# A change to a kernel

A Trainium2 kernel in Tile. Each change is traced through the code before it is run; then its result is given, and at the end why.

## The inputs

From the reference program:

~~~python
D_MODEL = 1024
BATCH = 1
SEQ = 256
DEPTH = 1
SB_HEADS = 8
SB_HEAD_DIM = 64
SB_WIDTH = SB_HEADS * SB_HEAD_DIM
SB_BLOCK = 128
GLA_HEADS = 4
GLA_DK = 64
GLA_DV = 128
GLA_KW = GLA_HEADS * GLA_DK
GLA_VW = GLA_HEADS * GLA_DV
GLA_RANK = 16
GLA_TAU = 16.0
GLA_CHUNK = 64
D_FF = 2816
CONV_WIDTH = 3
EPS = 1e-6
IN_SIZES = (SB_WIDTH, SB_WIDTH, SB_WIDTH,
            GLA_KW, GLA_KW, GLA_VW, GLA_VW,
            GLA_RANK,
            D_MODEL, D_MODEL)
IN_TOTAL = sum(IN_SIZES)
D_POOL = D_MODEL // 2
POOL_WINDOWS = (2, 4, 8, 16)
N_POOL_GROUPS = len(POOL_WINDOWS)
POOL_GROUP_DIM = D_POOL // N_POOL_GROUPS
V_HEAD_DIM = 64
N_HEADS = (D_MODEL // 2) // V_HEAD_DIM
D_ATTN = N_HEADS * V_HEAD_DIM
D_MIX = D_POOL + D_ATTN
QK_NOPE_DIM = 64
QK_ROPE_DIM = 32
QK_DIM = QK_NOPE_DIM + QK_ROPE_DIM
Q_LORA_RANK = D_MODEL // 4
KV_LORA_RANK = D_MODEL // 8
ROPE_THETA = 10000.0
Q_BLOCK = 128
D_IN_PROJ = D_POOL + Q_LORA_RANK + KV_LORA_RANK + QK_ROPE_DIM
N_EXPERTS = 32
def setup_inputs(seed=0):
    out = dict(first_inputs(seed))
    for name, value in second_inputs(seed + 1).items():
        if name != "x":
            out[name + "_2"] = value
    return out
def setup_inputs(seed=0):
    import zlib
    import numpy as np
    out = dict(_drawn_inputs(seed))
    spreads = {}
    factors = {'b_gate': 2.955, 'conv_b': 3.005, 'b_gate_up_2': 8.0, 'b_down_2': 8.0, 'b_router_2': 3.091}
    for name, (base, spread) in spreads.items():
        noise = np.random.default_rng([zlib.crc32(name.encode()), seed]).standard_normal(out[name].shape)
        drawn = base * np.exp(spread * noise) if base else spread * noise
        out[name] = __import__('jax').numpy.asarray(drawn.astype(out[name].dtype))
    for name, factor in factors.items():
        out[name] = (out[name] * factor).astype(out[name].dtype)
    return out
~~~

## The kernel

This version passes the check below. Parts that the changes do not touch are left out, as marked.

~~~python
from contextlib import ExitStack
import numpy as np
import concourse.bass as bass
import concourse.tile as tile
from concourse import mybir
F32 = mybir.dt.float32
F32R = mybir.dt.float32r
BF16 = mybir.dt.bfloat16
I32 = mybir.dt.int32
U32 = mybir.dt.uint32
AF = mybir.ActivationFunctionType
OP = mybir.AluOpType
AX = mybir.AxisListType
PSUM = bass.MemoryType.PSUM
PE = mybir.EngineType.PE
P = 128
T = 256
D = 1024
DC = 8
NF = 22
NE = 32
CAP = 64
EPS = 1e-6
NEG = -1.0e30
RING_A = 3
RING_B = 2
RING_C = 5
RING = RING_A + RING_B + RING_C
QSCALE = 96.0 ** -0.5
ALPHA = 1.702
LIMIT = 7.0
VEC = {}
_n = 0
for _name, _w in (("norm_mix", 8), ("b_gate", 16), ("gla_norm", 4), ("norm_ffn", 8), ("conv_w", 66),
                  ("conv_b", 22), ("norm_final", 8), ("attn_norm", 8), ("b_pool", 4), ("pool_scale", 4),
                  ("q_a", 2), ("kv_a", 1), ("out_pool", 4), ("out_attn", 4)):
    VEC[_name] = (_n, _n + _w)
    _n += _w
NVEC = _n
CST = {}
_n = 0
for _name, _w in (("suf", 128), ("ugla", 128), ("sbmask", 128), ("mlamask", 128), ("glamask", 128),
                  ("invcnt", 64), ("rope", 8), ("ksel", 64)):
    CST[_name] = (_n, _n + _w)
    _n += _w
# ... lines 46 to 52 stand in the diff
TWO_PI = 6.283185307179586
MAGIC = 12582912.0
PI_LO = 3.1415925
TWO_PI_PARTS = (6.28125, 0.0019350051879882812, 3.0199159795074593e-07)
W_IN_ORDER = (("gqk", 1536), ("gv", 2048), ("sbq", 0), ("sbk", 512), ("sbv", 1024), ("gr", 2560),
              ("gs0", 3088), ("gs1", 3600), ("gg0", 4112), ("gg1", 4624))
def constants():
    i = np.arange(P)
    c = np.zeros((P, NCST), np.float32)
# ... lines 62 to 64 left out
    put("suf", np.where(i[:, None] >= i[None, :], -1.0, 0.0))
    same = (i[:, None] // 64) == (i[None, :] // 64)
    put("ugla", np.where(same & (i[:, None] <= i[None, :]), 1.0 / 16.0, 0.0))
    put("sbmask", np.where(i[:, None] < i[None, :], 0.0, NEG))
    put("mlamask", np.where(i[None, :] <= i[:, None], 0.0, NEG))
    put("glamask", np.where(same & (i[:, None] <= i[None, :]), 1.0, 0.0))
    t = np.arange(16)
    put("invcnt", np.concatenate([1.0 / np.minimum(t + 1, w) for w in (2, 4, 8, 16)])[None, :])
    r = np.zeros((P, 8), np.float32)
    half = 16
    inv = (np.float32(10000.0) ** (-np.arange(half, dtype=np.float32) / np.float32(half))).astype(np.float32)
    for p in range(P):
        j = p % 32
        r[p, 0] = inv[j % 16]
        cos = (p // 32) % 2 == 0
        r[p, 1] = -1.0 if cos else 0.0
        r[p, 2] = np.float32(np.pi / 2) if cos else 0.0
        r[p, 3] = 0.0 if cos else (-1.0 if j < 16 else 1.0)
    put("rope", r)
# ... lines 84 to 90 stand in the diff
    return c, d
def layout(inp):
    a = {k: np.asarray(v) for k, v in inp.items()}
    o = {}
    o["xT"] = a["x"][0].T.reshape(DC, P, T).transpose(1, 0, 2)
    col = lambda v: np.asarray(v).reshape(-1, P).T
    vec = np.zeros((P, NVEC), np.float32)
    for name, v in (("norm_mix", a["norm_mix_g"]), ("b_gate", a["b_gate"]), ("gla_norm", a["gla_norm_g"]),
# ... lines 99 to 107 left out
    kp = lambda m: m.reshape(-1, P, m.shape[-1]).transpose(1, 0, 2)
    o["wga"] = kp(w[:, 3072:3088])
    o["win"] = np.stack([kp(w[:, s:s + 512]) for _, s in W_IN_ORDER])
    o["wau"] = a["w_alpha_up"][0]
    o["bal"] = a["b_alpha"]
    o["wbr"] = np.stack([kp(a["w_branch_sb"][0]), kp(a["w_branch_gla"][0])])
    o["wout"] = np.stack([kp(a["w_out"][0][:, s:s + 512]) for s in (0, 512)])
    wf = a["w_ffn_in"][0]
    o["wfi"] = np.stack([kp(np.concatenate([wf[:, b:b + 128] for b in
# ... lines 117 to 121 left out
    o["win2"] = np.stack([kp(np.concatenate([w2[:, 512:896]] + [kr, kr[:, 16:], kr[:, :16]] * 2, 1)), kp(w2[:, :512])])
    wq = a["w_q_b_2"][0].reshape(256, 8, 96)
    o["wq"] = kp(np.concatenate([wq, wq[:, :, 80:96], wq[:, :, 64:80]], 2).reshape(256, 1024))
    wkv = a["w_kv_b_2"][0].reshape(128, 8, 128)
    o["wkv"] = np.concatenate([wkv[:, :, :64].reshape(128, 512), wkv[:, :, 64:].reshape(128, 512)], 1)
    o["wpool"] = a["w_pool_2"][0].transpose(1, 0, 2)
    o["pos"] = a["positions_2"]
    o["wo2"] = kp(a["w_out_2"][0])
    o["gffn"] = col(a["g_ffn_norm_2"])
    o["gfin"] = a["g_final_2"].reshape(1, D)
    o["wr"] = kp(a["w_router_2"][0])
    o["br"] = a["b_router_2"]
    wgu = a["w_gate_up_2"][0].reshape(NE, 2, 4, P, 2, D)
# ... lines 135 to 140 stand in the diff
def build(nc, tc, a, out, dump=lambda name, ap: None, upto=99):
    ctx = ExitStack()
    mm = nc.tensor.matmul
    act = nc.scalar.activation
    vtt = nc.vector.tensor_tensor
    vts = nc.vector.tensor_scalar
    stt = nc.vector.scalar_tensor_tensor
    with ctx:
# ... lines 149 to 156 stand in the diff
        mmp = fenter(tc.tile_pool(name="mm", bufs=4, space=PSUM))
        hl = fenter(tc.tile_pool(name="hl", side="right", bufs=3))
        fc = fenter(tc.tile_pool(name="fc", side="right", bufs=1))
# ... lines 160 to 168 stand in the diff
        def load(pool, name, shape, ap, dt=F32, eng=None):
            t = pool.tile(shape, dt, name=name)
# ... lines 171 to 187 stand in the diff
        xs = ExitStack()
        xp = xs.enter_context(tc.tile_pool(name="xp", side="right", bufs=1))
        xT = xp.tile([P, DC, T], F32, name="xT")
        for c in range(2):
            nc.sync.dma_start(out=xT[:, 4 * c:4 * c + 4, :], in_=a["xT"][:, 4 * c:4 * c + 4, :])
        vecs = load(fc, "vecs", [P, NVEC], a["vecs"])
        cst2 = load(cp, "cst2", [P, NCS2], a["cst2"])
        gf2 = load(cp, "gf2", [P, DC], a["gffn"])
        cst = load(fc, "cst", [P, NCST], a["cst"])
# ... lines 197 to 202 left out
        def const2(name):
            s, e = CS2[name]
            return cst2[:, s:e]
        ident = const2("ident")
        ones = cp.tile([P, P], F32, name="ones")
        nc.vector.memset(ones, 1.0)
        nones = fc.tile([P, P], F32, name="nones")
        nc.vector.memset(nones, -1.0)
        def rstd(ps, n, name):
# ... lines 212 to 214 left out
            vts(u, ps, 1.0 / n, EPS, op0=OP.mult, op1=OP.add)
            act(l, u, AF.Ln)
            act(y, l, AF.Exp, scale=-0.5)
            vtt(l, y, y, op=OP.mult)
            vtt(l, l, u, op=OP.mult)
            vts(l, l, -0.5, 1.5, op0=OP.mult, op1=OP.add)
            vtt(y, y, l, op=OP.mult)
            return y
        def split(src, n, name="", pool=None):
# ... lines 224 to 226 left out
            act(hi, src, AF.Copy)
            vtt(lo, src, hi[:].bitcast(F32), op=OP.subtract)
            return hi, lo
        def split3(src, k, n):
# ... lines 231 to 234 left out
            act(hv, src, AF.Copy)
            vtt(lv, src, hv.bitcast(F32), op=OP.subtract)
            return hv, lv
        def unit_b(ps, hv, lv, xh, xl, nk, start=True, stop=True):
            for k in range(nk):
                mm(ps, hv[:, k, :], xh[:, k, :], start=start and k == 0, stop=False, skip_group_check=True)
                mm(ps, hv[:, k, :], xl[:, k, :], start=False, stop=False, skip_group_check=True)
            for k in range(nk):
                mm(ps, lv[:, k, :], xh[:, k, :], start=False, stop=stop and k == nk - 1, skip_group_check=True)
        def tile_b(w, nk, xh, xl, evac, units=4):
            wv = w[:, :nk * units * 128].rearrange("p (k n) -> p k n", k=nk)
            per = 1024 // (nk * 128)
            ps = None
            hv = lv = None
            for u in range(units):
                if u % per == 0:
                    hv, lv = split3(wv[:, :, u * 128:(u + per) * 128], nk, per * 128)
                if u % 2 == 0:
                    ps = bank(mmp, "mm")
                o = (u % per) * 128
# ... lines 255 to 259 left out
        def tile_a(w, xh, xl, evac):
            wv = w[:].rearrange("p (k n) -> p k n", k=DC)
            ps = [bank(mmp, "mm") for _ in range(2)]
            for u in range(4):
                hv, lv = split3(wv[:, 2 * u:2 * u + 2, :], 2, 512)
                for part in range(3):
                    for kk in range(2):
                        k = 2 * u + kk
                        for tt in range(2):
                            lhs = (xh, xl, xh)[part][:, k, tt * 128:(tt + 1) * 128]
                            mm(ps[tt], lhs, (hv, hv, lv)[part][:, kk, :], start=u == 0 and part == 0 and kk == 0,
                               stop=u == 3 and part == 2 and kk == 1)
# ... lines 272 to 285 left out
        def colsum(sq, nk, ps, start=True, stop=True):
# ... lines 287 to 305 left out
        ap1 = ats.enter_context(tc.tile_pool(name="ap1", side="right", bufs=1))
# ... lines 307 to 313 left out
        for j, (name, _) in enumerate(W_IN_ORDER):
# ... lines 315 to 337 left out
        def ev_cols(dst, j0, scale=None):
# ... lines 339 to 362 left out
        for tt in range(2):
# ... lines 364 to 369 left out
        act(t1, t1, AF.Exp, scale=-1.0)
        act(t1, t1, AF.Ln, bias=1.0)
# ... lines 372 to 389 left out
        vtt(fl(qd), fl(gq), e1, op=OP.mult)
        e2 = s2()
        act(e2, cumf, AF.Exp, scale=-1.0)
        vtt(fl(ki), fl(gk), e2, op=OP.mult)
# ... lines 394 to 398 left out
        vtt(fl(ke), fl(gk), e3, op=OP.mult)
        fill(fillers, 2)
        gm = ap1.tile([P, 1, 128], I32, name="gm")
# ... lines 402 to 405 left out
        for tt in range(2):
# ... lines 407 to 410 left out
        for par in range(2):
            for hh in range(2):
                for tt in range(2):
                    rows = slice(par * 64, par * 64 + 64)
# ... lines 415 to 441 left out
        og = [bank(aux, "aux") for _ in range(2)]
        for par in range(2):
            rows = slice(par * 64, par * 64 + 64)
# ... lines 445 to 468 left out
        act(gl, gl, AF.Exp, scale=-0.5)
# ... lines 470 to 478 left out
        def sb_z(h):
            rows = slice((h % 2) * 64, (h % 2) * 64 + 64)
            z = bank(aux, "aux")
            mm(z[:, 0:256], sbk[rows, h // 2, 0:128], sbq[rows, h // 2, :], start=True, stop=False,
               skip_group_check=True)
            mm(z[:, 256:384], sbk[rows, h // 2, 128:256], sbq[rows, h // 2, 128:256], start=False, stop=False,
               skip_group_check=True)
# ... lines 486 to 502 left out
        def sb_o(h, w, ops):
            o = ops[(h % 2) * 64:(h % 2) * 64 + 64, 0:256]
            mm(o, sbv[:, 0, h * 64:(h + 1) * 64], w[:, 0:256], start=True, stop=False, skip_group_check=True)
            mm(o[:, 128:256], sbv[:, 1, h * 64:(h + 1) * 64], w[:, 256:384], start=False, stop=True,
               skip_group_check=True)
# ... lines 508 to 524 left out
        for i, _ in enumerate(sb()):
            fill(fillers, 2 if i % 3 else 1)
        while fillers:
            fill(fillers, 1)
        dump("osb", sh[:].bitcast(F32))
        table("silu_and_others")
        posi = ap1.tile([P, T], I32, name="posi")
        nc.gpsimd.dma_start(out=posi, in_=a["pos"].to_broadcast([P, T]))
# ... lines 533 to 540 left out
        gts(kk, kk, MAGIC, None, op0=OP.subtract)
        for cpi in TWO_PI_PARTS:
            stt(ang, kk, -cpi, ang, op0=OP.mult, op1=OP.add)
        vts(ang, ang, PI_LO, -PI_LO, op0=OP.min, op1=OP.max)
        act(kk, ang, AF.Abs)
        vts(kk, kk, rope[:, 1:2], rope[:, 2:3], op0=OP.mult, op1=OP.add)
        stt(ang, ang, rope[:, 3:4], kk, op0=OP.mult, op1=OP.add)
        vts(ang, ang, PI_LO, -PI_LO, op0=OP.min, op1=OP.max)
        act(cs, ang, AF.Sin)
        bg2 = fc.tile([P, 16], F32, name="bg2")
        vts(bg2, vec("b_gate", 0, 16), 0.5, None, op0=OP.mult)
# ... lines 552 to 556 left out
        for h in range(4):
            o = gl[:, h % 2, (h // 2) * 256:(h // 2 + 1) * 256]
            stt(o, o, vec("gla_norm", h), gr[:, h, :], op0=OP.mult, op1=OP.mult)
        gow = gl[:].rearrange("p a (b t) -> p b a t", b=2)
        for b in range(2):
            act(gh[:, 2 * b:2 * b + 2, :], gow[:, b, :, :], AF.Copy)
            vtt(glo[:, 2 * b:2 * b + 2, :], gow[:, b, :, :], gh[:, 2 * b:2 * b + 2, :].bitcast(F32), op=OP.subtract)
        dump("ogla", gh.bitcast(F32))
        for g in range(8):
            for q in (g, g + 8):
                act(gates[:, q, :], gates[:, q, :], AF.Tanh, scale=0.5, bias=bg2[:, q:q + 1])
# ... lines 568 to 571 left out
        for c2 in range(4):
            hs = [split3(v[:, :, c2 * 256:(c2 + 1) * 256], 4, 256) for v in wv]
            pb = [bank(mmp, "mm") for _ in range(2)]
            for b, (xa, xb) in enumerate(((sh, sl), (gh, glo))):
# ... lines 576 to 581 left out
            stt(ya, gates[:, c:c + 2, :].rearrange("p k t -> p (k t)"), 1.0, pb[0], op0=OP.add, op1=OP.mult)
            stt(yb, gates[:, 8 + c:10 + c, :].rearrange("p k t -> p (k t)"), 1.0, pb[1], op0=OP.add, op1=OP.mult)
            nc.gpsimd.tensor_tensor(ya, ya, yb, op=OP.add)
            act(yh[:, c:c + 2, :].rearrange("p k t -> p (k t)"), ya, AF.Copy)
            vtt(yl[:, c:c + 2, :].rearrange("p k t -> p (k t)"), ya,
                yh[:, c:c + 2, :].rearrange("p k t -> p (k t)").bitcast(F32), op=OP.subtract)
# ... lines 588 to 592 left out
        def ev_out(t0):
            def f(j, ps):
                c = 4 * t0 + 2 * j
                stt(x1[:, c:c + 2, :].rearrange("p k t -> p (k t)"), ps, 0.5,
                    xT[:, c:c + 2, :].rearrange("p k t -> p (k t)"), op0=OP.mult, op1=OP.add)
                q = tp.tile([P, 2, T], F32, name="t3")
                act(q, x1[:, c:c + 2, :], AF.Square)
                for i in range(2):
                    vts(fg[:, c + i, :], x1[:, c + i, :], vec("norm_ffn", c + i), None, op0=OP.mult)
                act(fh[:, c:c + 2, :], fg[:, c:c + 2, :], AF.Copy)
                vtt(flo[:, c:c + 2, :], fg[:, c:c + 2, :], fh[:, c:c + 2, :].bitcast(F32), op=OP.subtract)
                colsum(q, 2, st[:, :T], start=c == 0, stop=c == 6)
            return f
        for j in range(2):
            run(tile_b(wload(a["wout"][j].rearrange("p k n -> p (k n)")), DC, yh, yl, ev_out(j)))
        dump("x1", x1)
# ... lines 609 to 616 stand in the diff
        apad = [tp.tile([P, T + 2], F32, name="apad%d" % i, bufs=1) for i in range(2)]
        for t in apad:
            nc.vector.memset(t[:, 0:2], 0.0)
        actq = {}
        def ffn_pair(j, hv, lv):
            ps = bank(mmp, "mm")
            unit_b(ps[:, 0:T], hv[0], lv[0], fh, flo, DC)
            unit_b(ps[:, T:2 * T], hv[1], lv[1], fh, flo, DC)
            ap = apad[j % 2]
            vtt(ap[:, 2:T + 2], ps[:, 0:T], rf, op=OP.mult)
            g = tp.tile([P, T], F32, name="ffg")
            vtt(g, ps[:, T:2 * T], rf, op=OP.mult)
            b = tp.tile([P, T], F32, name="ffb")
            nc.gpsimd.tensor_scalar(b, ap[:, 0:T], vec("conv_w", j), vec("conv_b", j), op0=OP.mult, op1=OP.add)
            stt(b, ap[:, 1:T + 1], vec("conv_w", 22 + j), b, op0=OP.mult, op1=OP.add)
            stt(b, ap[:, 2:T + 2], vec("conv_w", 44 + j), b, op0=OP.mult, op1=OP.add)
# ... lines 633 to 636 left out
            act(hi, g, AF.Copy)
            vtt(lo, g, hi[:].bitcast(F32), op=OP.subtract)
            actq[j] = (hi, lo)
        def ffn_out(k, hv, lv, cs=range(8), first=False, last=False):
            hi, lo = actq[k]
            for c in cs:
# ... lines 643 to 645 left out
                mm(o, w1, hi, start=first and c % 2 == 0, stop=False, skip_group_check=True)
                mm(o, w1, lo, start=False, stop=False, skip_group_check=True)
                mm(o, w2, hi, start=False, stop=last, skip_group_check=True)
        wo = {}
        done = 0
        for j in range(11):
# ... lines 652 to 659 left out
            for i in range(2):
                hv, lv = zip(*[split3(wv[:, :, (2 * i + s) * 128:(2 * i + s + 1) * 128], DC, 128) for s in range(2)])
# ... lines 662 to 666 left out
        while done < NF - 2:
# ... lines 668 to 679 left out
        bX = enter(tc.tile_pool(name="bX", side="left", bufs=1))
        bx = ExitStack()
        b2x = bx.enter_context(tc.tile_pool(name="b2x", side="left", bufs=1))
        X = bX.tile([P, DC, T], F32, name="X")
# ... lines 684 to 688 left out
        for c in range(DC):
            hc = h2[:, c, :]
            act(vh[:, c, :], hc, AF.Copy, scale=gfa[:, c:c + 1])
            stt(vl[:, c, :], hc, gfa[:, c:c + 1], vh[:, c, :].bitcast(F32), op0=OP.mult, op1=OP.subtract)
# ... lines 693 to 695 left out
            act(q[:, 1, c % 2, :], hc, AF.Square, scale=vec("norm_final", c))
            if c % 2 == 1:
                q_ = tp.tile([P, 2, T], F32, name="nsa", bufs=2)
                vtt(q_, q[:, :, 0, :], q[:, :, 1, :], op=OP.add)
                mm(st, ones, q_[:].rearrange("p a t -> p (a t)"), start=c == 1, stop=c == DC - 1)
# ... lines 701 to 709 left out
        act(f12(y12), f12(y12), AF.Exp, scale=-0.5)
# ... lines 711 to 720 left out
        b2 = front.enter_context(tc.tile_pool(name="b2", side="right", bufs=1))
# ... lines 722 to 729 left out
        wexp = [eload(i) for i in range(RING_A + RING_B)]
# ... lines 731 to 751 left out
        ra = b2.tile([P, 2, T], F32, name="pt", bufs=2)
        rb = b2.tile([P, 2, T], F32, name="pt", bufs=2)
# ... lines 754 to 756 left out
        act(rb, rb, AF.Exp, scale=-0.5)
# ... lines 758 to 776 left out
        ps = bank(mmp, "mm")
# ... lines 778 to 791 left out
        for tt in range(2):
# ... lines 793 to 854 left out
        def mla_t(pr):
            ps = bank(mmp, "mm")
            for i in range(3):
                nc.tensor.transpose(ps[:, i * 128:(i + 1) * 128], pr[:, i * 128:(i + 1) * 128], ident)
            pt = b2.tile([P, 384], F32, name="pt", bufs=2)
            nc.scalar.copy(pt, ps[:, 0:384])
            return pt
        def mla_o(p, pts):
            ops = bank(mmp, "mm")
            for st_ in range(2):
                for i in range(2):
                    h = 2 * p + i
                    o = ops[i * 64:i * 64 + 64, 128 * st_:256]
                    mm(o, V[:, st_, h * 64:(h + 1) * 64], pts[i][:, 256 * st_:256 + 128 * st_], start=st_ == 0,
                       stop=st_ == 1, skip_group_check=True)
            act(q3[:, p, :], ops[:, 0:T], AF.Square)
            act(mh[:, 4 + p, :], ops[:, 0:T], AF.Copy, scale=vec("out_attn", p))
            stt(ml[:, 4 + p, :], ops[:, 0:T], vec("out_attn", p), mh[:, 4 + p, :].bitcast(F32),
                op0=OP.mult, op1=OP.subtract)
        def heads():
            prs, pts = {}, {}
            for i in range(8 + 4):
# ... lines 877 to 879 left out
                if 0 <= i - 2 < 8:
                    pts[i - 2] = mla_t(prs.pop(i - 2))
                    yield
                if i >= 4 and i % 2 == 0:
                    mla_o((i - 4) // 2, [pts.pop(i - 4), pts.pop(i - 3)])
                    yield
        yb = [[bank(aux, "aux") for _ in range(2)] for _ in range(2)]
        def out_part(half, ys, first):
            for k in range(4):
                kc = 4 * half + k
                hi, lo = split(wo2[half][:, k * 1024:(k + 1) * 1024], 1024)
                for tt in range(2):
                    s_ = slice(tt * 128, (tt + 1) * 128)
                    for nh in range(2):
                        n_ = slice(nh * 512, (nh + 1) * 512)
                        for part in range(3):
                            mm(ys[tt][nh], (mh, ml, mh)[part][:, kc, s_], (hi, hi, lo)[part][:, n_],
                               start=first and k == 0 and part == 0, stop=k == 3 and part == 2, skip_group_check=True)
                    yield
        def residual():
            for tt in range(2):
                for c in range(DC):
                    mm(yb[tt][c // 4][:, (c % 4) * 128:(c % 4 + 1) * 128], X[:, c, tt * 128:(tt + 1) * 128], ident,
                       start=c % 4 == 0, stop=False, skip_group_check=True)
# ... lines 904 to 908 left out
        for _ in hd:
# ... lines 910 to 917 left out
        x2m = bX.tile([P, 2, D], F32, name="X")
        x2 = x2m
        for tt in range(2):
            for nh in range(2):
                nc.scalar.copy(x2[:, tt, nh * 512:(nh + 1) * 512], yb[tt][nh])
        ya = [[bank(aux, "aux") for _ in range(2)] for _ in range(2)]
        op1 = out_part(1, ya, True)
        for _ in range(3):
            next(op1)
        sta = bank(mmp, "mm")
        for tt in range(2):
            for c in range(4):
                mm(sta[:, tt:tt + 1], q3[:, c, tt * 128:(tt + 1) * 128], ones[:, 0:1], start=c == 0, stop=c == 3)
        run(op1)
        rt_ = b2.tile([P, 2], F32, name="rt_")
        vts(rt_, sta[:, 0:2], 1.0 / 512, EPS, op0=OP.mult, op1=OP.add)
        act(rt_, rt_, AF.Ln)
        act(rt_, rt_, AF.Exp, scale=-0.5)
        for tt in range(2):
            for nh in range(2):
                n_ = slice(nh * 512, (nh + 1) * 512)
                stt(x2m[:, tt, n_], ya[tt][nh], rt_[:, tt:tt + 1], x2[:, tt, n_], op0=OP.mult, op1=OP.add)
# ... lines 940 to 952 stand in the diff
            ss = mo.tile([P, 2, 2], F32, name="ss")
            for tt in range(2):
                for nh in range(2):
                    act(junk, src(tt, nh), AF.Square, accum_out=ss[:, tt, nh:nh + 1])
            u = mo.tile([P, 2], F32, name="tr_u")
            l = mo.tile([P, 2], F32, name="tr_l")
            r = mo.tile([P, 2], F32, name=name)
            vtt(u, ss[:, :, 0], ss[:, :, 1], op=OP.add)
            vts(u, u, 1.0 / D, EPS, op0=OP.mult, op1=OP.add)
            act(l, u, AF.Ln)
            act(r, l, AF.Exp, scale=-0.5)
            vtt(l, r, r, op=OP.mult)
            vtt(l, l, u, op=OP.mult)
            vts(l, l, -0.5, 1.5, op0=OP.mult, op1=OP.add)
            vtt(r, r, l, op=OP.mult)
            return r
        hT = rp.tile([P, 2, DC, 128], F32, name="hT")
        lps = bank(pm, "pm")
        for tt in range(2):
            for nh in range(2):
                ps = bank(pm, "pm")
                for j in range(4):
                    nc.tensor.transpose(ps[:, j * 128:(j + 1) * 128],
                                        x2m[:, tt, nh * 512 + j * 128:nh * 512 + (j + 1) * 128], ident)
                o = hT[:, tt, 4 * nh:4 * nh + 4, :].rearrange("p a b -> p (a b)")
                (nc.scalar.copy if nh == 0 else nc.vector.tensor_copy)(o, ps)
        for tt in range(2):
            for c in range(DC):
                mm(lps[:, tt * NE:(tt + 1) * NE], hT[:, tt, c, :], wr[:, c, :], start=c == 0, stop=c == DC - 1)
        y = [[bank(aux, "aux") for _ in range(2)] for _ in range(2)]
        for tt in range(2):
            for nh in range(2):
                mm(y[tt][nh], ident, x2m[:, tt, nh * 512:(nh + 1) * 512], start=True, stop=False, skip_group_check=True)
        rm = token_rstd("rm", lambda tt, nh: x2m[:, tt, nh * 512:(nh + 1) * 512],
                        rp.tile([P, 512], F32, name="junk"))
        lg = rp.tile([P, 2, NE], F32, name="lg")
        for tt in range(2):
            stt(lg[:, tt, :], lps[:, tt * NE:(tt + 1) * NE], rm[:, tt:tt + 1], br, op0=OP.mult, op1=OP.add)
        dump("lg", lg)
        mx = rp.tile([P, 2, 8], F32, name="rmx")
        ix = rp.tile([P, 2, 8], U32, name="rix")
        ixf = rp.tile([P, 2, 4], F32, name="rixf")
        g4 = rp.tile([P, 2, 4], F32, name="g4")
        gs = rp.tile([P, 2], F32, name="gs")
        for tt in range(2):
            nc.vector.max(mx[:, tt, :], lg[:, tt, :])
            nc.vector.max_index(ix[:, tt, :], mx[:, tt, :], lg[:, tt, :])
            vts(g4[:, tt, :], mx[:, tt, 0:4], mx[:, tt, 0:1], None, op0=OP.subtract)
            act(g4[:, tt, :], g4[:, tt, :], AF.Exp, accum_out=gs[:, tt:tt + 1])
        nc.vector.reciprocal(gs, gs)
        nc.vector.tensor_copy(ixf, ix[:, :, 0:4])
        vtt(g4, g4, gs[:].unsqueeze(2).to_broadcast([P, 2, 4]), op=OP.mult)
        oh = rp.tile([P, 8, NE], F32, name="roh")
        og = rp.tile([P, 8, NE], F32, name="rog")
        flat8 = lambda t: t[:].rearrange("p a b -> p (a b)").unsqueeze(2).to_broadcast([P, 8, NE])
        vtt(oh, const2("iota32").unsqueeze(1).to_broadcast([P, 8, NE]), flat8(ixf), op=OP.is_equal)
        vtt(og, oh, flat8(g4), op=OP.mult)
        M = rp.tile([P, 2, NE], F32, name="M")
        G = mo.tile([P, 2, NE], F32, name="G")
        nc.vector.tensor_reduce(M, oh[:].rearrange("p (t k) e -> p t e k", t=2), axis=AX.X, op=OP.add)
        nc.vector.tensor_reduce(G, og[:].rearrange("p (t k) e -> p t e k", t=2), axis=AX.X, op=OP.add)
        ps = bank(pm, "pm")
        uex = const2("uex")
        mm(ps[:, 0:32], uex, M[:, 0, :], start=True, stop=True)
        mm(ps[:, 32:64], ones, M[:, 0, :], start=True, stop=False)
        mm(ps[:, 32:64], uex, M[:, 1, :], start=False, stop=True)
        mm(ps[:, 64:96], ones, M[:, 0, :], start=True, stop=False)
        mm(ps[:, 64:96], ones, M[:, 1, :], start=False, stop=True)
# ... lines 1021 to 1158 stand in the diff
    nc = _bacc.Bacc("TRN2", target_bir_lowering=False, num_devices=1)
    arrays = layout(inputs)
    a = {k: nc.dram_tensor("in_" + k, v.shape, mybir.dt.from_np(v.dtype), kind="ExternalInput").ap()
         for k, v in arrays.items()}
    out = nc.dram_tensor("out_0", (1, T, D), F32, kind="ExternalOutput").ap()
    with tile.TileContext(nc) as tc:
        build(nc, tc, a, out)
    r = _run(nc, [{"in_" + k: v for k, v in arrays.items()}], core_ids=[0])
    return r.results[0]["out_0"]
~~~

## The check

Each version is built for the chip and then run in the instruction-level simulator with its race detector on. The run must end, and the outputs must be finite and agree with the reference within bounds. A version can fail by a data race, a semaphore race, a deadlock, NaN or inf, wrong values, a read of memory that it has not written, or a refusal by the build. The simulator fills memory that was never written with NaN and refuses most reads of bytes that still belong to an earlier tile. Tile gives a tile its slot at its first write; tiles of one tag take their slots in the order in which the code first writes them, while other ready work may be reordered; a deadlock over slots is found when the kernel is built.

## Change 1, to the kernel above

~~~diff
--- before.py
+++ after.py
@@ -46,7 +46,7 @@
 NCST = _n
 CS2 = {}
 _n = 0
-for _name, _w in (("ident", 128), ("uex", 128), ("iota", 128), ("iota32", 32), ("pow2", 32)):
+for _name, _w in (("ident", 128), ("uex", 128), ("iota", 256), ("iota32", 32), ("pow2", 32)):
     CS2[_name] = (_n, _n + _w)
     _n += _w
 NCS2 = _n
@@ -84,7 +84,7 @@
     put("ksel", np.where((i[:, None] < 64) & (i[:, None] % 32 == np.arange(64)[None, :] % 32), 1.0, 0.0))
     d = np.zeros((P, NCS2), np.float32)
     for name, v in (("ident", np.eye(P)), ("uex", np.where(i[:, None] < i[None, :], 1.0, 0.0)),
-                    ("iota", (i % CAP + 1)[None, :]), ("iota32", np.arange(32)[None, :]),
+                    ("iota", (np.arange(4 * CAP) + 1)[None, :]), ("iota32", np.arange(32)[None, :]),
                     ("pow2", 2.0 ** (np.arange(32) % 16)[None, :])):
         a, b = CS2[name]
         d[:, a:b] = v
@@ -135,6 +135,7 @@
     wdn = a["w_down_2"][0].reshape(NE, 1, 2, 4, P, D)
     o["wexp"] = np.concatenate([wgu.transpose(0, 4, 1, 3, 2, 5).reshape(NE, 4, P, 4096),
                                 wdn.transpose(0, 1, 2, 4, 3, 5).reshape(NE, 2, P, 4096)], 1)
+    o["wexp"][NE - 1, 4:6] = wdn[NE - 1, 0].reshape(2, 4, P, 2, 512).transpose(3, 2, 0, 1, 4).reshape(2, P, 4096)
     o["bgu"] = a["b_gate_up_2"][0].reshape(NE, 4, 512).transpose(1, 0, 2).reshape(P, 512)
     o["bdn"] = a["b_down_2"][0]
     return {k: np.ascontiguousarray(v) for k, v in o.items()}
@@ -149,8 +150,7 @@
         enter = ctx.enter_context
         enter(tc.manual_schedule(engines={PE, mybir.EngineType.SP}))
         cp = enter(tc.tile_pool(name="cp", bufs=1))
-        rings = [(enter(tc.tile_pool(name="ra", bufs=RING_A)), RING_A)]
-        slot = [0]
+        ring = [enter(tc.tile_pool(name="ra", bufs=RING_A))] * RING_A
         aux = enter(tc.tile_pool(name="aux", bufs=4, space=PSUM))
         front = ExitStack()
         fenter = front.enter_context
@@ -160,9 +160,10 @@
         rs = fenter(tc.tile_pool(name="rs", side="right", bufs=1))
         phase = ExitStack()
         ctx.push(phase)
-        def table(name):
+        def table(name, after=None):
             phase.close()
-            pre = tc.keep_in_program_order(nc.scalar.preload_act_table_set(name))
+            with tc.issue_after(after.ins) if after else ExitStack():
+                pre = tc.keep_in_program_order(nc.scalar.preload_act_table_set(name))
             phase.enter_context(tc.issue_after(pre.ins if hasattr(pre, "ins") else pre))
         LNEXP = "natural_log_exp_and_others"
         table(LNEXP)
@@ -171,17 +172,17 @@
             (eng or nc.sync).dma_start(out=t, in_=ap)
             return t
         def ring_tile():
-            slots = [r for r, k in rings for _ in range(k)]
-            t = slots[slot[0] % len(slots)].tile([P, 4096], F32, name="w")
-            slot[0] += 1
-            return t
+            ring.append(ring.pop(0))
+            return ring[-1].tile([P, 4096], F32, name="w")
         def wload(ap, n=4096):
             t = ring_tile()
             nc.sync.dma_start(out=t[:, :n], in_=ap)
             return t
         def eload(i):
             t = ring_tile()
-            nc.sync.dma_start(out=t, in_=a["wexp"][i // 6, i % 6])
+            cuts = (0, 4096) if i < 6 * NE - 4 else (0, 2048, 4096) if i < 6 * NE - 1 else (0, 2048, 3072, 4096)
+            for p, q in zip(cuts, cuts[1:]):
+                nc.sync.dma_start(out=t[:, p:q], in_=a["wexp"][i // 6, i % 6, :, p:q])
             return t
         def bank(pool, name):
             return pool.tile([P, 512], F32, name=name)
@@ -609,8 +610,7 @@
         table(LNEXP)
         rf = rstd(st[:, :T], D, "rf")
         ats.close()
-        rings.append((enter(tc.tile_pool(name="rb", side="left", bufs=RING_B)), RING_B))
-        slot[0] = 0
+        ring.extend([enter(tc.tile_pool(name="rb", side="left", bufs=RING_B))] * RING_B)
         tp = xs.enter_context(tc.tile_pool(name="fp", side="right", bufs=2))
         table("gelu_apprx_tanh_and_others")
         acc = [bank(aux, "aux") for _ in range(4)]
@@ -940,13 +940,18 @@
         dump("x2", x2m)
         bx.close()
         front.close()
-        rings.append((enter(tc.tile_pool(name="rc", side="left", bufs=RING_C)), RING_C))
-        slot[0] = RING_A + RING_B
+        ring[:0] = [enter(tc.tile_pool(name="rc", side="left", bufs=RING_C))] * RING_C
         mo = enter(tc.tile_pool(name="mo", side="right", bufs=1))
         rt = ExitStack()
         rp = rt.enter_context(tc.tile_pool(name="rp", side="right", bufs=1))
         pm = rt.enter_context(tc.tile_pool(name="pm", bufs=4, space=PSUM))
-        bgu = load(mo, "bgu", [P, 512], a["bgu"])
+        bgu = load(rp, "bgu", [P, 512], a["bgu"])
+        bgh = mo.tile([P, 512], F32R, name="bgh")
+        bgl = mo.tile([P, 512], F32R, name="bgl")
+        identr = mo.tile([P, P], F32R, name="identr")
+        nc.scalar.copy(identr, ident)
+        nc.scalar.copy(bgh, bgu)
+        vtt(bgl, bgu, bgh[:].bitcast(F32), op=OP.subtract)
         bdn = load(mo, "bdn", [NE, D], a["bdn"])
         wexp += [eload(i) for i in range(RING_A + RING_B, RING)]
         def token_rstd(name, src, junk):
@@ -1021,138 +1026,243 @@
         pos = mo.tile([P, 2, NE], F32, name="pos1")
         stt(pos[:].rearrange("p a e -> p (a e)"), ps[:, 0:64], 1.0, M[:].rearrange("p a e -> p (a e)"),
             op0=OP.add, op1=OP.mult)
-        cnt = mo.tile([1, NE], I32, name="cnt")
-        extra = mo.tile([1, NE], I32, name="extra")
-        cf = mo.tile([1, NE], F32, name="cf")
-        over = mo.tile([1, 2], F32, name="over")
-        word = mo.tile([1, 2], I32, name="word")
-        vts(cf, ps[0:1, 64:96], float(CAP), None, op0=OP.is_gt)
-        vtt(cf, cf, const2("pow2")[0:1, :], op=OP.mult)
-        nc.vector.tensor_reduce(over, cf[:].rearrange("p (a b) -> p a b", a=2), axis=AX.X, op=OP.add)
+        cf = mo.tile([1, 3, NE], F32, name="cf")
+        over = mo.tile([1, 6], F32, name="over")
+        word = mo.tile([1, 6], I32, name="word")
+        for b in range(3):
+            stt(cf[:, b, :], ps[0:1, 64:96], float((b + 1) * CAP), const2("pow2")[0:1, :], op0=OP.is_gt, op1=OP.mult)
+        nc.vector.tensor_reduce(over, cf[:].rearrange("p b (h e) -> p (b h) e", h=2), axis=AX.X, op=OP.add)
         nc.vector.tensor_copy(word, over)
-        cx = mo.tile([1, NE], F32, name="cx")
-        vts(cx, ps[0:1, 64:96], 1.0, -1.0, op0=OP.max, op1=OP.add)
-        nc.vector.tensor_copy(cnt, cx)
-        vts(extra, cnt, 6, None, op0=OP.arith_shift_right)
-        gt = mo.tile([NE, 2, 128], F32, name="gt")
-        ps = bank(pm, "pm")
-        for tt in range(2):
-            nc.tensor.transpose(ps[0:NE, tt * 128:(tt + 1) * 128], G[:, tt, :], ident)
-        nc.scalar.copy(gt[:].rearrange("p a b -> p (a b)"), ps[0:NE, 0:256])
         rt.close()
-        wk = enter(tc.tile_pool(name="wk", side="right", bufs=2))
+        wk = enter(tc.tile_pool(name="wk", side="right", bufs=1))
         wi = enter(tc.tile_pool(name="wi", side="right", bufs=1))
         pgu = enter(tc.tile_pool(name="pgu", bufs=1, space=PSUM))
         pg = enter(tc.tile_pool(name="pg", bufs=2, space=PSUM))
         iota = const2("iota")
-        _, words = nc.values_load_multi_w_load_instructions(word, min_val=0, max_val=65535)
-        def prep_expert(e, pcol, wk):
-            oh = wk.tile([P, 2, CAP], F32, name="oh")
-            og = wk.tile([P, 2, 2 * CAP], F32, name="og")
-            for tt in range(2):
-                nc.gpsimd.tensor_scalar(oh[:, tt, :], iota[:, 0:CAP], pcol(tt), rm[:, tt:tt + 1], op0=OP.is_equal, op1=OP.mult)
-                nc.gpsimd.tensor_scalar(og[:, tt, :], iota, pcol(tt), G[:, tt, e:e + 1], op0=OP.is_equal, op1=OP.mult)
-            xps = bank(pg, "tr")
-            for c in range(DC):
+        stash = [wi.tile([P, 512], F32, name="um%d" % i) for i in range(3)]
+        for t in stash:
+            nc.gpsimd.memset(t, 0.0)
+        for nh in range(2):
+            nc.sync.dma_start(out=stash[nh][0:1, :], in_=a["gfin"][:, nh * 512:(nh + 1) * 512])
+        def onehots(es, scale, name, block=0):
+            t = wk.tile([P, 2, len(es) * CAP], F32, name=name)
+            for i, e in enumerate(es):
                 for tt in range(2):
-                    mm(xps[:, c * CAP:(c + 1) * CAP], x2m[:, tt, c * 128:(c + 1) * 128], oh[:, tt, :],
-                       start=tt == 0, stop=tt == 1)
-            xg = wk.tile([P, DC, CAP], F32, name="xg")
-            vtt(xg, xps[:].rearrange("p (a b) -> p a b", a=DC), gf2[:].unsqueeze(2).to_broadcast([P, DC, CAP]), op=OP.mult)
+                    nc.gpsimd.tensor_scalar(t[:, tt, i * CAP:(i + 1) * CAP], iota[:, block * CAP:(block + 1) * CAP],
+                                            pos[:, tt, e:e + 1], scale(e, tt), op0=OP.is_equal, op1=OP.mult)
+            return t
+        def rcol(e, tt):
+            return rm[:, tt:tt + 1]
+        def gcol(e, tt):
+            return G[:, tt, e:e + 1]
+        def gather(xg, oh, n, part):
+            per = 512 // n
+            ps = bank(pg, "tr")
+            for j in range(per):
+                for tt in range(2):
+                    c = part * per + j
+                    mm(ps[:, j * n:(j + 1) * n], x2m[:, tt, c * 128:(c + 1) * 128], oh[:, tt, :], start=tt == 0,
+                       stop=tt == 1)
+            cs_ = slice(part * per, (part + 1) * per)
+            vtt(xg[:, cs_, :], ps[:].rearrange("p (a b) -> p a b", a=per),
+                gf2[:, cs_].unsqueeze(2).to_broadcast([P, per, n]), op=OP.mult)
+        def scatter(og, ot):
             ops = bank(pg, "tr")
             for tt in range(2):
                 nc.tensor.transpose(ops[:, tt * 128:(tt + 1) * 128], og[:, tt, :], ident)
-            ot = wk.tile([P, T], F32, name="ot")
             nc.scalar.copy(ot, ops[:, 0:T])
-            return xg, ot
-        def hidden(e, xg, wg, wu):
+        def hidden(e, xg, wg, wu, um):
             gu = [bank(pgu, "g"), bank(pgu, "u")]
-            gm = wk.tile([P, 512], F32, name="gm", bufs=1)
-            sg = wk.tile([P, 512], F32, name="sg", bufs=1)
-            um = wk.tile([P, 512], F32, name="um", bufs=1)
             for i, ws in enumerate((wg, wu)):
-                for hf in range(2):
-                    q = 32 * (2 * i + hf)
-                    mm(gu[i][hf * 64:hf * 64 + 64, :], ident[q:q + 32, q + e:q + e + 1].to_broadcast([32, CAP]),
-                       bgu[q:q + 32, :], start=True, stop=False, skip_group_check=True)
+                for part in (bgh, bgl):
+                    for hf in range(2):
+                        q = 32 * (2 * i + hf)
+                        mm(gu[i][hf * 64:hf * 64 + 64, :], identr[q:q + 32, q + e:q + e + 1].to_broadcast([32, CAP]),
+                           part[q:q + 32, :], start=part is bgh, stop=False, skip_group_check=True)
                 for k in range(DC):
                     for hf in range(2):
                         mm(gu[i][hf * 64:hf * 64 + 64, :], xg[:, k, :],
                            ws[k // 4][:, (k % 4) * D + hf * 512:(k % 4) * D + (hf + 1) * 512],
                            start=False, stop=k == DC - 1, skip_group_check=True)
+                t = wk.tile([P, 512], F32, name="sg")
                 if i == 0:
-                    vts(gm, gu[0], LIMIT, None, op0=OP.min)
-                    act(sg, gm, AF.Sigmoid, scale=ALPHA)
-                    vtt(gm, gm, sg, op=OP.mult)
-            vts(um, gu[1], LIMIT, -LIMIT, op0=OP.min, op1=OP.max)
-            stt(um, um, 1.0, gm, op0=OP.add, op1=OP.mult)
-            return um
-        def down(um, wd, wd_pool):
-            tps = bank(pg, "tr")
+                    vts(um, gu[0], LIMIT, None, op0=OP.min)
+                    act(t, um, AF.Sigmoid, scale=ALPHA)
+                    vtt(um, um, t, op=OP.mult)
+                else:
+                    vts(t, gu[1], LIMIT, -LIMIT, op0=OP.min, op1=OP.max)
+                    stt(um, t, 1.0, um, op0=OP.add, op1=OP.mult)
+        def turn(um, at=None):
+            ps = bank(pg, "tr")
             for j in range(4):
-                nc.tensor.transpose(tps[:, j * 128:(j + 1) * 128], um[:, j * 128:(j + 1) * 128], ident)
-            at = wk.tile([P, 4, 2, CAP], F32, name="at", bufs=1)
-            nc.scalar.copy(at[:].rearrange("p a b c -> p (a b c)"), tps)
-            dps = bank(pg, "tr")
+                nc.tensor.transpose(ps[:, j * 128:(j + 1) * 128], um[:, j * 128:(j + 1) * 128], ident)
+            if at is None:
+                at = wk.tile([P, 4, 2, CAP], F32, name="sg")
+            nc.scalar.copy(at[:], ps[:].rearrange("p (a b c) -> p a b c", a=4, b=2))
+            return at
+        def down(at, wd):
+            ps = bank(pg, "tr")
             for k in range(DC):
                 for dh in range(2):
-                    mm(dps[dh * 64:dh * 64 + 64, :], at[:, k % 4, k // 4, :],
+                    mm(ps[dh * 64:dh * 64 + 64, :], at[:, k % 4, k // 4, :],
                        wd[k // 4][:, (k % 4) * D + dh * 512:(k % 4) * D + (dh + 1) * 512],
                        start=k == 0, stop=k == DC - 1, skip_group_check=True)
-            ds = wd_pool.tile([P, 512], F32, name="ds")
-            nc.scalar.copy(ds, dps)
-            return ds
-        def combine(ot, ds):
-            for tt in range(2):
-                for dh in range(2):
-                    r_ = slice(dh * 64, dh * 64 + 64)
-                    mm(y[tt][dh], ot[r_, tt * 128:(tt + 1) * 128], ds[r_, :], start=False, stop=False,
-                       skip_group_check=True)
-        def overflow(e, weights):
-            with tc.If(((words[e // 16] >> (e % 16)) & 1) > 0, preferred_fallthrough_block=False):
-                wg, wu, wd = weights()
-                ext = nc.values_load(extra[0:1, e:e + 1], min_val=0, max_val=3)
-                po = wi.tile([P, 2], F32, name="po")
-                nc.vector.tensor_copy(po, pos[:, :, e])
-                with tc.For_i(0, ext, 1):
-                    vts(po, po, float(CAP), None, op0=OP.subtract)
-                    xg_, ot_ = prep_expert(e, lambda tt: po[:, tt:tt + 1], wi)
-                    combine(ot_, down(hidden(e, xg_, wg, wu), wd, wi))
-        nxt = prep_expert(0, lambda tt: pos[:, tt, 0:1], wk)
+            return ps
+        def down_half(at, wdh):
+            ps = bank(pg, "tr")
+            for k in range(DC):
+                r_ = slice((k % 2) * 64, (k % 2) * 64 + 64)
+                mm(ps[r_, :], at[:, k % 4, k // 4, :], wdh[:, k * 512:(k + 1) * 512], start=k < 2, stop=k >= DC - 2,
+                   skip_group_check=True)
+            return ps
+        def over_if(e, block):
+            w = words[2 * (block - 1) + e // 16]
+            return tc.If(((w >> (e % 16)) & 1) > 0, preferred_fallthrough_block=False)
+        def over_hidden(e, wg, wu, oh, block=1, check=True):
+            with over_if(e, block) if check else ExitStack():
+                oh_ = onehots([e], rcol, "ohy", block) if oh is None else oh
+                xg_ = wi.tile([P, DC, CAP], F32, name="xgx")
+                gather(xg_, oh_, CAP, 0)
+                hidden(e, xg_, wg, wu, stash[block - 1])
+                if block < 3:
+                    over_hidden(e, wg, wu, None, block + 1)
+        def over_down(e, wd, block=1, check=True):
+            with over_if(e, block) if check else ExitStack():
+                ot_ = wi.tile([P, T], F32, name="otx")
+                scatter(onehots([e, e], gcol, "og", block), ot_)
+                st_ = stash[block - 1]
+                at_ = turn(st_)
+                for dh, ps in enumerate(down_half(at_, w) for w in wd) if e == NE - 1 else ((None, down(at_, wd)),):
+                    nc.scalar.copy(st_, ps)
+                    for tt in range(2):
+                        for d_ in range(2) if dh is None else (dh,):
+                            r_ = slice(d_ * 64, d_ * 64 + 64) if dh is None else slice(0, 128)
+                            mm(y[tt][d_], ot_[r_, tt * 128:(tt + 1) * 128], st_[r_, :], start=False, stop=False,
+                               skip_group_check=True)
+                if block < 3:
+                    over_down(e, wd, block + 1)
+        def pair_onehots(e):
+            return onehots([e, e + 1], rcol, "oh"), onehots([e, e + 1], gcol, "og")
+        def combine(ot, ds, tt, rows=slice(0, 128), halves=(0, 1)):
+            for dh in halves:
+                mm(y[tt][dh], ot[rows, tt * 128:(tt + 1) * 128], ds[rows, dh * 512:(dh + 1) * 512], start=False,
+                   stop=False, skip_group_check=True)
+        def xg_tile():
+            return wk.tile([P, DC, 2 * CAP], F32, name="xg")
+        def ot_tile():
+            return wk.tile([P, T], F32, name="ot", bufs=2)
+        oh, og = pair_onehots(0)
+        xg = xg_tile()
+        for part in range(2):
+            gather(xg, oh, 2 * CAP, part)
+        ot = ot_tile()
+        scatter(og, ot)
+        gt = wi.tile([P, T], F32, name="otx")
+        ps = bank(pg, "tr")
+        for tt in range(2):
+            nc.tensor.transpose(ps[0:NE, tt * 128:(tt + 1) * 128], G[:, tt, :], ident)
+        nc.scalar.copy(gt[0:NE, :], ps[0:NE, 0:T])
+        words = None
         pend = None
         for e in range(NE):
             while len(wexp) < 6 * e + 6:
                 wexp.append(eload(len(wexp)))
             wg, wu, wd = (wexp[6 * e + 2 * i:6 * e + 2 * i + 2] for i in range(3))
-            xg, ot = nxt
-            um = hidden(e, xg, wg, wu)
-            if e + 1 < NE:
-                nxt = prep_expert(e + 1, lambda tt: pos[:, tt, e + 1:e + 2], wk)
-            if pend is not None:
-                combine(*pend)
-            else:
+            odd = e % 2
+            um = wk.tile([P, 512], F32, name="um")
+            if e > 0:
+                ohx = onehots([e], rcol, "ohx", 1)
+            hidden(e, xg[:, :, odd * CAP:(odd + 1) * CAP], wg, wu, um)
+            if e == 0:
                 for tt in range(2):
                     for nh in range(2):
-                        mm(y[tt][nh], gt[:, tt, :], bdn[:, nh * 512:(nh + 1) * 512], start=False, stop=False,
+                        mm(y[tt][nh], gt[0:NE, tt * 128:(tt + 1) * 128], bdn[:, nh * 512:(nh + 1) * 512], start=False, stop=False,
                            skip_group_check=True)
-            pend = (ot, down(um, wd, wk))
-            while len(wexp) < min(6 * e + RING, 6 * NE):
+                gfin = mo.tile([P, D], F32, name="bdn")
+                for nh in range(2):
+                    ps = bank(pg, "tr")
+                    mm(ps, ones[0:1, :], stash[nh][0:1, :], start=True, stop=True)
+                    nc.scalar.copy(gfin[:, nh * 512:(nh + 1) * 512], ps)
+                _, words = nc.values_load_multi_w_load_instructions(word, min_val=0, max_val=65535)
+            if e == NE - 1:
+                with over_if(e, 1):
+                    over_hidden(e, wg, wu, ohx, check=False)
+                    over_down(e, wd, check=False)
+            elif e > 0:
+                over_hidden(e, wg, wu, ohx)
+            while len(wexp) < min(6 * e + 4 + RING, 6 * NE):
                 wexp.append(eload(len(wexp)))
-            if e > 0:
-                overflow(e, lambda: (wg, wu, wd))
-        combine(*pend)
-        def again():
-            w = [eload(i) for i in range(6)]
-            return w[0:2], w[2:4], w[4:6]
-        overflow(0, again)
-        gfin = ring_tile()[:, 0:D]
-        nc.sync.dma_start(out=gfin, in_=a["gfin"].to_broadcast([P, D]))
-        r = token_rstd("rfin", lambda tt, nh: y[tt][nh], wk.tile([P, 512], F32, name="sg", bufs=1))
-        for tt in range(2):
+            if e == 0:
+                at = turn(um)
+            elif not odd:
+                combine(*pend, 0)
+                at = turn(um)
+                combine(*pend, 1)
+            elif e + 1 < NE:
+                oh, og = pair_onehots(e + 1)
+                xg = xg_tile()
+                gather(xg, oh, 2 * CAP, 0)
+                at = turn(um)
+                gather(xg, oh, 2 * CAP, 1)
+                ot_next = ot_tile()
+                scatter(og, ot_next)
+            else:
+                combine(ot, ds, 0, slice(0, 64))
+                at = turn(um, wk.tile([P, 4, 2, 2 * CAP], F32, name="xg")[:, :, :, 0:CAP])
+                combine(ot, ds, 1, slice(0, 64))
+                ot_last = ot_tile()
+                scatter(onehots([e, e], gcol, "og"), ot_last)
+            if e == NE - 2:
+                with over_if(0, 1):
+                    w = [eload(i) for i in range(4)]
+                    over_hidden(0, w[0:2], w[2:4], None, check=False)
+                    for i in range(2):
+                        nc.sync.dma_start(out=w[i], in_=a["wexp"][0, 4 + i])
+                    over_down(0, w[0:2], check=False)
+            if not odd:
+                ds = wk.tile([P, D], F32, name="ds")
+            if e < NE - 1:
+                ps = down(at, wd)
+                for dh in range(2):
+                    nc.scalar.copy(ds[odd * 64:odd * 64 + 64, dh * 512:(dh + 1) * 512], ps[dh * 64:dh * 64 + 64, :])
+            if 0 < e < NE - 1:
+                over_down(e, wd)
+            while len(wexp) < min(6 * e + 6 + RING, 6 * NE):
+                wexp.append(eload(len(wexp)))
+            if odd and e + 1 < NE:
+                pend = (ot, ds)
+                ot = ot_next
+        ds = wk.tile([P, D], F32, name="ds")
+        ss = mo.tile([P, 2, 2], F32, name="ss")
+        junk = wk.tile([P, 512], F32, name="sg")
+        res = [[stash[0], stash[2]], [stash[1], wk.tile([P, 512], F32, name="um")]]
+        table(LNEXP, nc.scalar.copy(ds[:, 0:512], down_half(at, wd[0])))
+        ps = down_half(at, wd[1])
+        nc.scalar.copy(ds[:, 512:768], ps[:, 0:256])
+        nc.vector.tensor_copy(ds[:, 768:1024], ps[:, 256:512])
+        for tt in range(2):
+            combine(ot_last, ds, tt, halves=(0,))
+            act(junk, y[tt][0], AF.Square, accum_out=ss[:, tt, 0:1])
+            vtt(res[tt][0], y[tt][0], gfin[:, 0:512], op=OP.mult)
+        for tt in range(2):
+            combine(ot_last, ds, tt, halves=(1,))
+        u, b, r, l = (mo.tile([P, 2], F32, name=n) for n in ("fin_u", "fin_b", "fin_r", "fin_l"))
+        vts(b, ss[:, :, 0], 1.0 / D, EPS, op0=OP.mult, op1=OP.add)
+        for tt in range(2):
+            c = slice(tt, tt + 1)
+            act(junk, y[tt][1], AF.Square, accum_out=ss[:, tt, 1:2])
+            act(l[:, c], ss[:, tt, 1:2], AF.Ln, scale=1.0 / D, bias=b[:, c])
+            act(r[:, c], l[:, c], AF.Exp, scale=-0.5)
+            stt(u[:, c], ss[:, tt, 1:2], 1.0 / D, b[:, c], op0=OP.mult, op1=OP.add)
+            stt(u[:, c], r[:, c], u[:, c], r[:, c], op0=OP.mult, op1=OP.mult)
+            vts(u[:, c], u[:, c], -0.5, 1.5, op0=OP.mult, op1=OP.add)
+            vtt(r[:, c], r[:, c], u[:, c], op=OP.mult)
+        rf = [r[:, tt:tt + 1] for tt in range(2)]
+        for tt in range(2):
+            act(res[tt][0], res[tt][0], AF.Copy, scale=rf[tt])
+            stt(res[tt][1], y[tt][1], rf[tt], gfin[:, 512:1024], op0=OP.mult, op1=OP.mult)
             for nh in range(2):
-                o = wk.tile([P, 512], F32, name=("gm", "um")[nh], bufs=1)
-                stt(o, y[tt][nh], r[:, tt:tt + 1], gfin[:, nh * 512:(nh + 1) * 512], op0=OP.mult, op1=OP.mult)
-                nc.sync.dma_start(out=out[0, tt * 128:(tt + 1) * 128, nh * 512:(nh + 1) * 512], in_=o)
+                nc.sync.dma_start(out=out[0, tt * 128:(tt + 1) * 128, nh * 512:(nh + 1) * 512], in_=res[tt][nh])
 def kernel(**inputs):
     import concourse.bacc as _bacc
     from concourse.bass_utils import run_bass_kernel_spmd as _run
~~~

### Trace

1. The hunks in order:
   - `iota` widens from 128 to 256 columns, with values 1..256.
   - The last expert's down weights are repacked by output half.
   - `rings`/`slot` become one rotating list `ring`.
   - `table` gains `after`.
   - `eload` splits its last DMAs.
   - rb is appended to the list and rc is put in front of it.
   - `bgu` moves to `rp`, with f32r parts `bgh`/`bgl` and `identr`.
   - The overflow counts become three threshold words.
   - `wk` drops to bufs=1, and `stash` tiles are added.
   - Gather and scatter work on expert pairs (tags `oh`, `og`, `xg`, `ot`, `ds`).
   - Overflow splits into `over_hidden`/`over_down`, and expert 0's overflow moves into trip e=30.
   - The final norm is rewritten.

2. Constants. `d[:, a:b] = v` receives `np.arange(256) + 1` into 256 columns. Block b reads `iota[:, 64b:64b+64]`, values 64b+1..64b+64, for b = 0..3. `pos` is 1-based with 0 for unrouted tokens, so block 0 matches ranks 1..64 and block 3 ranks 193..256. T is 256, so no rank is lost.

3. Down repack for expert 31. The source is `(2, 4, P, 2, 512)` and the transpose gives (half, P, 2, 4, 512). `down_half` reads `wdh[:, k * 512:(k + 1) * 512]` with k = 4a+b and lhs `at[:, k % 4, k // 4, :]`, so the indices agree. Even k goes to partitions 0-63 and odd k to 64-127. `onehots([e, e], ...)` duplicates the scatter matrix over both halves, so combining over 128 rows sums even and odd k.

4. Words. `stt` gives (count > 64(b+1)) * pow2. The reduction yields six sums in order (b, h), and `words[2 * (block - 1) + e // 16]` reads exactly that. Each sum is at most 65535 and exact. `words` is loaded at the end of trip 0 and first used at e=1.

5. PSUM: aux 4, pgu 2 and pg 2 make 8 banks, after `rt.close()` returns `pm`. Bias matmuls use f32r operands written by `nc.scalar.copy` and a subtract. The first of each half has start=True and the later ones False. The halves lie in different quadrants, so under the Trainium skill's PSUM page one start does not clear the other's bits.

6. `gfin` uses tag `bdn` in `mo`. Its first write follows the matmuls that read `bdn` at e=0. It multiplies `ones[0:1, :]` by `stash[nh][0:1, :]`, written by the DMA after the memset. No later read of `bdn` exists, so the slot frees.

7. Ring order. Initially there are three ra entries, and `extend` adds two rb. `ring[:0] = ... * RING_C` makes the five rc entries next, then the five old entries in rotation. Expert tiles 0..4 took one full turn of the old five, and 5..9 take rc. From then on tile n shares a pool with n-10. Does each pool's oldest tile equal n-10? A pool with k entries in the ten-cycle sees exactly k tiles per turn, so yes.

8. Normal trips.
   - e=0: after `hidden(0)` the list grows to 14, so tiles 10..13 replace 0..3, which `hidden` has read. After `down` it grows to 16, and 14, 15 replace 4, 5.
   - e=15: tiles 90..95 are used. The first loop raises the list from 100 to 104, replacing 90..93, and the second to 106, replacing 94, 95. The overflow code sits before each loop, so it reads live tiles. These trips close.

9. Trip e=30. On entry the list is 6*29+6+10 = 190. `wd` is tiles 184, 185. After `hidden(30)` and `over_hidden(30)` the bound is min(194, 192) = 192, so tiles 190, 191 replace 180, 181. The ten slots now hold 182..191. Of these, 182, 183 (wu of expert 30) are finished, 184, 185 await `down`, and 186..191 await expert 31.

10. Next comes `at = turn(um)`, and then the block `if e == NE - 2:` opens `over_if(0, 1)` with `w = [eload(i) for i in range(4)]`. How many slots can be free? Tiles 182 and 183 give two. The third and fourth loads need the slots of 184 and 185. Their last readers are `ps = down(at, wd)` and `over_down(e, wd)`, both written below the If. PE and SP are under `manual_schedule`, and an If block is scheduled as a unit, so `down` cannot move ahead of it. The third load waits for a release that comes only after the block, while the block cannot finish without that load. No other slot exists, because 186..191 are read even later, in trip 31.

11. Same place, a second buffer. `turn` without `at` allocates `wk.tile([P, 4, 2, CAP], F32, name="sg")`, and `wk` has bufs=1. Inside the If, `over_hidden(0, ...)` calls `hidden`, which takes `t = wk.tile([P, 512], F32, name="sg")`. The outer `at` is still to be read by `down` after the If. The one `sg` slot is therefore also held across the block that needs it. Could the runtime condition avoid this? The slots are assigned to the instructions when the kernel is built, whether or not the branch would be taken, so the cycle stands.

12. Do the other uses of `sg` avoid it? In trip 15 `over_hidden` precedes `turn`, and `over_down` with its own `turn` follows `down`, so `at` is dead by then. In trip 31 `at` is placed in tag `xg` after the last `hidden`, and the joint overflow precedes it. Only the expert-0 block falls between a `turn` and its `down`.

13. Tail. `ds` is written in columns 0-511, 512-767 and 768-1023 before its readers. `res` reuses `stash` after the last overflow, and tag `um` after `turn(um)`. Each `ss` column is written before its reader. Nothing there fails earlier than the build.

14. Weighing: the arithmetic and layouts hold where printed. The expert-0 overflow block needs four ring slots with two free, and also needs the single `sg` slot held by `at`. Both are certain on every schedule and independent of data. The forecast is a deadlock over slots, found when the kernel is built.

Verdict before the run: it deadlocks (chance of passing: 3 in 100).

### Result

The version deadlocked.

~~~text
DeadlockException: Deadlock detected!
Tile w_22257 (needed by I-22242, BassTileConditionalBlock from kernel.py::1216) is waiting for a slot of tag 'w' (without tag= or offset=, a tile's tag is its name) of pool 'ra' (bufs=3); all of that tag's slots are held by w_21642, w_22224, w_22227.
If the tiles on a line above must be live at the same time, raise bufs= for their tag or give some of them another tag.
  line 1274, in kernel: with tile.TileContext(nc) as tc:
~~~

## Trying a fix

Steps 10 and 11 found it. By the load order, `w_22257` in block `I-22242` is likely the third load; `w_22224` and `w_22227` are tiles 190 and 191, `w_21642` tile 184. The block must follow `over_down(e, wd)`, which also stops it overwriting expert 30's `stash`.

~~~diff
--- before.py
+++ after.py
@@ -1213,11 +1213,4 @@
                 ot_last = ot_tile()
                 scatter(onehots([e, e], gcol, "og"), ot_last)
-            if e == NE - 2:
-                with over_if(0, 1):
-                    w = [eload(i) for i in range(4)]
-                    over_hidden(0, w[0:2], w[2:4], None, check=False)
-                    for i in range(2):
-                        nc.sync.dma_start(out=w[i], in_=a["wexp"][0, 4 + i])
-                    over_down(0, w[0:2], check=False)
             if not odd:
                 ds = wk.tile([P, D], F32, name="ds")
@@ -1228,4 +1221,11 @@
             if 0 < e < NE - 1:
                 over_down(e, wd)
+            if e == NE - 2:
+                with over_if(0, 1):
+                    w = [eload(i) for i in range(4)]
+                    over_hidden(0, w[0:2], w[2:4], None, check=False)
+                    for i in range(2):
+                        nc.sync.dma_start(out=w[i], in_=a["wexp"][0, 4 + i])
+                    over_down(0, w[0:2], check=False)
             while len(wexp) < min(6 * e + 6 + RING, 6 * NE):
                 wexp.append(eload(len(wexp)))
~~~

After `over_down(30)`, tiles 182 to 185 and `at` are dead. The four loads are numbers 192 to 195 in the rotation and take exactly those slots, while 186 to 191 stay for expert 31. `xg`, `ot` and `ds` stay live, but the block allocates none of those tags. The `stash` tiles are free too. No space is added. The remaining risk is a later fault in the tail that the deadlock hid. Chance of passing: 88 in 100.

The patched version was refused by the build.

~~~text
DOES NOT COMPILE: (Matmult: I-5415)Source Kernel "kernel:"File "kernel.py",line 1080 [INTERNAL_ERROR] [NCC_IXCG864] ISA check failed
 6# 0x000055D96626459B in bin/walrus_driver
[cut]
~~~

### A second try, on top of the first

The run shows the first try closed the slot deadlock, which had hidden a fault of instruction encoding. Line 1080, counted from the hunk header, is the bias `mm` in `hidden`: `identr` against `bgh` or `bgl`, both `F32R`, at `gu[i][hf * 64:hf * 64 + 64, :]`. The Trainium skill's PSUM page says that float32r matmuls force all column groups. With `hf` = 1 the output starts at partition 64, whose column tile cannot span all groups, so this is the likely refusal. The message is cut and does not name the field. The change brought it in by splitting `bgu`. One repair is a dtype that may address each half. The earlier fp32 `ident` and `bgu` product did so and built. The main matmuls beside it stay fp32, so only the bias split is withdrawn.

~~~diff
--- before.py
+++ after.py
@@ -946,11 +946,5 @@
         rp = rt.enter_context(tc.tile_pool(name="rp", side="right", bufs=1))
         pm = rt.enter_context(tc.tile_pool(name="pm", bufs=4, space=PSUM))
-        bgu = load(rp, "bgu", [P, 512], a["bgu"])
-        bgh = mo.tile([P, 512], F32R, name="bgh")
-        bgl = mo.tile([P, 512], F32R, name="bgl")
-        identr = mo.tile([P, P], F32R, name="identr")
-        nc.scalar.copy(identr, ident)
-        nc.scalar.copy(bgh, bgu)
-        vtt(bgl, bgu, bgh[:].bitcast(F32), op=OP.subtract)
+        bgu = load(mo, "bgu", [P, 512], a["bgu"])
         bdn = load(mo, "bdn", [NE, D], a["bdn"])
         wexp += [eload(i) for i in range(RING_A + RING_B, RING)]
@@ -1075,9 +1069,8 @@
             gu = [bank(pgu, "g"), bank(pgu, "u")]
             for i, ws in enumerate((wg, wu)):
-                for part in (bgh, bgl):
-                    for hf in range(2):
-                        q = 32 * (2 * i + hf)
-                        mm(gu[i][hf * 64:hf * 64 + 64, :], identr[q:q + 32, q + e:q + e + 1].to_broadcast([32, CAP]),
-                           part[q:q + 32, :], start=part is bgh, stop=False, skip_group_check=True)
+                for hf in range(2):
+                    q = 32 * (2 * i + hf)
+                    mm(gu[i][hf * 64:hf * 64 + 64, :], ident[q:q + 32, q + e:q + e + 1].to_broadcast([32, CAP]),
+                       bgu[q:q + 32, :], start=True, stop=False, skip_group_check=True)
                 for k in range(DC):
                     for hf in range(2):
~~~

The bias product returns to the operands and shape that built before the change, with one start per half in separate quadrants, so the refused instruction disappears. `bgu` must outlive `rt.close()`, hence `mo`. That pool gives up 4608 bytes per partition for `bgh`, `bgl` and `identr` and takes 2048 for `bgu`, so space shrinks. The ring repair is untouched. What remains is a further refusal or a wrong value in the rewritten tail, which has not run yet. Chance of passing: 87 in 100.

The patched version passed the check.

The run confirms that the bias product in fp32 is accepted and that the moved block no longer deadlocks; the patched version was not run on a chip. It does not show which field of the float32r instruction was refused, nor whether the inputs of the check take expert 0's overflow branch, and the moved block was not tested alone to the end. The patch cures both faults. It gives up the `bgh`/`bgl` split with `identr`. The printed code shows no further place to mend.

## Why change 1 failed

Two rules decide the case. A Tile `If` is scheduled as one unit, and `manual_schedule` keeps PE in program order, so a slot whose last reader is a matmul written below the block cannot serve a load inside it. Before the change, expert 0's overflow was written after the loop and after `combine(*pend)`, when no expert tile had a reader left to come.

The second fault is one of encoding. The Trainium skill's PSUM page gives float32r matmuls a forced `col_grp` of 0xf, which likely does not fit an output that starts at partition 64. The fp32 bias operands protected that line before the change, and the runs bear this out as far as the dtype: the build refused the float32r product and took the fp32 one.

On a chip. The build stops while the instructions are being ordered, so no program exists and nothing reaches a chip.

The trace in hindsight. The forecast of the deadlock was right, and steps 9 and 10 decided it. Step 1 is false in "three threshold words": `word` is `[1, 6]`, six words from three thresholds, as step 4 has it. Step 4 is false in "at the end of trip 0": the load closes the `if e == 0:` block that follows `hidden`, ahead of that trip's `turn` and `down`, though its first use is at e=1 as stated.

Step 5 passed the f32r bias matmuls after looking at what writes their operands, at their start flags and at the quadrants of the halves, and the build then refused one of them. Step 11's second cycle over `sg` follows from the code, but the message does not name it and no run tested it alone. Steps 10 to 12 also leave out `stash`: expert 0's `hidden` would have overwritten `stash[0]` between expert 30's `over_hidden` and `over_down`, as the first try notes; that would give wrong values if both experts overflow.

The patched version keeps the `ring` rotation, the six words, the repacked weights and the tail, and it passed, so steps 2, 3, 7 and 13, and what step 4 says of the six words and their order, are borne out as far as the check's inputs reach.

To carry over. When a conditional block that loads its own tiles is placed inside a loop trip, count the tag's slots whose last reader is written above the block, or may be moved ahead of it, and see that they are no fewer than the tiles of that tag that it takes, counting no more tiles than the tag has slots. Do the same for every other tag of which the block takes a tile, counting no more tiles than the tag has slots, and check that no tile that the block overwrites is still to be read after it. When a matmul's dtype changes, check its output's start partition, and the form of its operands, against what that dtype allows.
